# A change to a kernel

A Trainium2 kernel in raw Bass. Each change is traced through the code before it is run; then its result is given, and at the end why.

## The inputs

From the reference program:

~~~python
D_MODEL = 1024
BATCH = 1
SEQ = 256
DEPTH = 1
DEC_BATCH = 8
DEC_SEQ = 8
PAST_LEN = 2048
PAGE_SIZE = 128
N_META = 16
HEAD_DIM = 64
A_WIDTH = D_MODEL // 2
A_HEADS = A_WIDTH // HEAD_DIM
B_WIDTH = D_MODEL // 2
B_HEADS = B_WIDTH // HEAD_DIM
W_LORA = 64
A_LORA = 64
G_LORA = 128
A_PROJ = 3 * A_WIDTH + W_LORA + A_LORA + G_LORA
B_PROJ = 3 * B_WIDTH + B_HEADS
P_TOTAL = A_PROJ + B_PROJ + 2 * D_MODEL
N_GROUPS = 4
EXP_PER_GROUP = 8
N_EXPERTS = N_GROUPS * EXP_PER_GROUP
TOP_K_IN_GROUP = 2
EXPERT_FF = D_MODEL // 4
Q_BLOCK = 128
RMS_EPS = 1e-6
GN_EPS = 64e-5
NEG_INF = -1e30
kernel_name = 'rwkv7_fox_gated_hier_moe_step'
~~~

The reference program's inputs, by name, type and shape:

~~~text
x_prompt: float32 [1, 256, 1024]
x_sample: float32 [8, 8, 1024]
cache_k: float32 [1, 160, 128, 8, 64]
cache_v: float32 [1, 160, 128, 8, 64]
cache_logf: float32 [1, 160, 128, 8]
state_rwkv: float32 [1, 8, 8, 64, 64]
state_shift: float32 [1, 8, 1792]
page_table: int32 [8, 16]
meta_tokens: float32 [16, 1024]
ln1_w: float32 [1, 1024]
w_in: float32 [1, 1024, 5384]
rwkv_mu: float32 [1, 1792]
rwkv_w0: float32 [1, 512]
rwkv_w2: float32 [1, 64, 512]
rwkv_a0: float32 [1, 512]
rwkv_a2: float32 [1, 64, 512]
rwkv_g2: float32 [1, 128, 512]
rwkv_k_k: float32 [1, 512]
rwkv_k_a: float32 [1, 512]
rwkv_r_k: float32 [1, 8, 64]
rwkv_lnx_w: float32 [1, 512]
rwkv_lnx_b: float32 [1, 512]
fox_q_norm: float32 [1, 64]
fox_k_norm: float32 [1, 64]
fox_f_bias: float32 [1, 8]
proj_a: float32 [1, 512, 1024]
proj_b: float32 [1, 512, 1024]
w_out: float32 [1, 1024, 1024]
ln2_w: float32 [1, 1024]
router_grp: float32 [1, 1024, 4]
router_exp: float32 [1, 1024, 32]
exp_w1: float32 [1, 32, 1024, 256]
exp_w3: float32 [1, 32, 1024, 256]
exp_w2: float32 [1, 32, 256, 1024]
ln_f: float32 [1024]
~~~

## The kernel

This version passes the check below. Parts that the changes do not touch are left out, as marked.

~~~python
# ... lines 1 to 3 stand in the diff
from contextlib import ExitStack
DM, SEQ, NMETA, HD = 1024, 256, 16, 64
DB, DS = 8, 8
PAGE, NPAGES = 128, 16
AW = BW = DM // 2
NH = AW // HD
NPAIR = NH // 2
LORA, GL = 64, 128
AP_ = 3 * AW + 2 * LORA + GL
NG, EPG, FF = 4, 8, 256
NE = NG * EPG
LP = NMETA + SEQ
NS = DB * DS
T = LP + NS
P = 128
KT = DM // P
ROWS = [P, P, T - 2 * P]
NT = len(ROWS)
ATILES = AP_ // P
ZC = 1 + LP + DB * (1 + DS)
TW = NT * P
CH = 32
LAST = LP % CH
NCH = LP // CH + 1
DECAY = math.exp(-0.5)
RMS_EPS, GN_EPS, NEG = 1e-6, 64e-5, -1e30
SLOTS, SLOT = 8, 2048
CAP = 32
QE = P // CAP
NQD = NE // QE
# ... lines 34 to 44 left out
class Ring:
    def __init__(self):
        self.fills = [0] * SLOTS
class Space:
    def __init__(self, tensor, lo, hi):
        self.t, self.at, self.hi = tensor, lo, hi
    def __call__(self, *shape, parts=P):
        n = math.prod(shape)
        assert self.at + n <= self.hi, (self.at, n, self.hi)
        v = self.t[0:parts, self.at:self.at + n]
        self.at += n
        if len(shape) > 1:
            names = [f"d{i}" for i in range(len(shape))]
            v = v.rearrange(f"p ({' '.join(names)}) -> p {' '.join(names)}",
                            **{a: s for a, s in zip(names[1:], shape[1:])})
        return v
def bc(ap, axis, n):
    shape = list(ap.shape)
    return ap.unsqueeze(axis).broadcast_to(shape[:axis] + [n] + shape[axis:])
def build(nc, A, O):
    f32, i32 = mybir.dt.float32, mybir.dt.int32
    ALU, ACT, AX = mybir.AluOpType, mybir.ActivationFunctionType, mybir.AxisListType
    add, sub, mult, vmax, vmin = ALU.add, ALU.subtract, ALU.mult, ALU.max, ALU.min
    ctx = ExitStack()
    sems = {}
    def S(name):
        if name not in sems:
            sems[name] = nc.alloc_semaphore(name=name)
        return sems[name]
    def retire():
        old = [n for n in sems if not n.startswith("slot_full")]
        nc.clear_and_free_semaphores([sems.pop(n) for n in old])
        nc.all_engine_barrier()
    with ctx:
        NF = 53000
        arena = ctx.enter_context(nc.sbuf_tensor("arena", [P, NF], f32))
        pt_row = ctx.enter_context(nc.sbuf_tensor("pt_row", [1, DB * NPAGES], i32))
# ... lines 82 to 88 stand in the diff
        headones = keep(P)
        tri_tok = keep(P)
        n_st, m_si = (keep(NT, CH) for _ in range(2))
        cm4 = keep(4)
        ident32 = keep(CH)
        prm = keep(NPRM)
        half_bc = keep(P)
        small = keep(256)
        mark_x = keep.at
        xnT = keep(KT, T)
        obT = keep(NPAIR, T)
        q_all = keep(DB, NPAIR, 2 * DS)
        knT = keep(NPAIR, NS)
        newmask = keep(DB, NH, DS, parts=DS)
# ... lines 103 to 109 stand in the diff
        za = sp1(ATILES, ZC)
        zb = sp1(NT, 3 * BW)
        qkT = sp1(2 * NPAIR, T)
        lf = sp1(NT, NH)
        causal01 = sp1(NT, LP)
        addmask = sp1(NT, LP)
        selneg = sp1(NH, P, parts=NH)
        cT = sp1(LP, parts=NH)
        mark1 = sp1.at
        xt = sp1(NT, DM)
        mark_xn = sp1.at
        xn = sp1(NT, DM)
        lnb = sp1(DM)
        prm_rows = sp1(P)
        qkn = sp1(2, HD)
        fb = sp1(NH)
        wf = sp1(KT, NH)
        shift_tm = sp1(AP_, parts=DB)
        cn_tm = sp1(NH)
        cn8 = sp1(DB, NH, parts=DS)
        shift_out = sp1(AP_, parts=1 + DB)
        lft = sp1(4, NT, NH)
        junk = xn
        ss, ms, rt, rstd = (small[:, i * NT:(i + 1) * NT] for i in range(4))
        s16 = [sp1(NT, 2 * NH) for _ in range(4)]
        sq = xt
        spf = Space(arena, mark_xn, mark_xn + NT * DM)
        fp, fpT = spf(2, 3, P), spf(2, 3, P)
        fm, fmT = spf(LP), spf(NT, P)
        qm = spf(NPAIR, 2 * NMETA)
        selm = spf(P, parts=NH)
        rep16 = spf(P, parts=NMETA)
        fnm, fsum, frs = (spf(2, 2) for _ in range(3))
        mnm, msum, mrs = (spf(1) for _ in range(3))
        UNITS = [(g, e) for g in range(NPAIR) for e in range(2)]
        NU = len(UNITS)
        vcol = lambda h: slice(2 * BW + h * HD, 2 * BW + (h + 1) * HD)
        PW = [P, P, NMETA]
        f_st, f_si = (sp1(NT, P) for _ in range(2))
        cmg = sp1(P // DS)
        A_vs = O["v_s"].rearrange("(b t) n -> b t n", t=DS)
        def page_numbers(sp, s, b):
            return [sp.value_load(pt_row[0:1, bass.ds(b * NPAGES + 4 * (s % 4) + n, 1)], min_val=0,
                                  max_val=A["ck"].shape[0] - 1) for n in range(4)]
        def load_pages(sp, s, pages):
            src = A["ck"] if s < 4 else A["cv"]
            for n in range(4):
                sp.dma_start(slot[s][:, n * BW:(n + 1) * BW],
                             src[bass.ds(pages[n], 1)].rearrange("a p n -> (a p) n")).then_inc(full[s], 16)
        gates_dram = nc.dram_tensor("gates_dram", (2 * (DM // P), P, T), f32, kind="Internal").ap()
        NGT = 2 * (DM // P)
        GT_PRE, GT_LEVELS, GT_PAIRS = 6, 10, 12
        stage = [arena[:, NF - (2 - i) * T:NF - (1 - i) * T] for i in range(2)]
        def merge_load(n):
            return A["w_proj"][n] if n < 4 else A["w_out"][n - 4]
        def gate_mm(pe, j, b, ks):
            n, a = divmod(j, 2)
            if a == 0 and ks[0] == 0:
                pe.wait_ge(full[n], first_fill[n])
            w = slot[n].rearrange("p (k a n) -> p k a n", k=KT, a=2)
# ... lines 170 to 177 stand in the diff
        first_fill = [16 * (2 + (s in aslots)) if s < 6 else 32 for s in range(SLOTS)]
        with nc.Block("proj") as block:
            @block.sync
            def _(sp):
                sp.dma_start(xt[0:NMETA, 0, :], A["meta"]).then_inc(S("x_in0"), 16)
                sp.dma_start(xt[NMETA:P, 0, :], A["xp"][0:P - NMETA, :]).then_inc(S("x_in0"), 16)
                sp.dma_start(xt[:, 1, :], A["xp"][P - NMETA:2 * P - NMETA, :]).then_inc(S("x_in1"), 16)
                sp.dma_start(xt[0:NMETA, 2, :], A["xp"][2 * P - NMETA:SEQ, :]).then_inc(S("x_in2"), 16)
                sp.dma_start(xt[NMETA:ROWS[2], 2, :], A["xs"]).then_inc(S("x_in2"), 16)
                sp.dma_start(lnb, ln_row[0, :].partition_broadcast(P)).then_inc(S("ln_in"), 16)
                for c, pair in enumerate(zslots):
                    for half, s in enumerate(pair):
                        sp.dma_start(slot[s], A["w_zb"][c, half]).then_inc(full[s], 16)
                for c, s in enumerate(aslots):
                    if s < 6:
                        sp.wait_ge(S("zb_ps"), 3 * (s // 2) + 3)
                    sp.dma_start(slot[s], A["w_za"][c]).then_inc(full[s], 16)
                for s in (5, 6, 7, 0, 1, 2, 3, 4):
                    if s == 5:
                        sp.wait_ge(S("zb_ps"), 9)
                    else:
                        sp.wait_ge(S("za_ps"), 2 * aslots.index(s) + 2)
                    sp.dma_start(slot[s], A["w_gate"][s]).then_inc(full[s], 16)
                sp.wait_ge(S("pt_in"), 32)
            @block.gpsimd
            def _(pool):
                ch = Chain(pool, S("pool_self"))
                def mask(ap, pattern, op, fill, basev, cmul):
                    ch(nc.gpsimd.affine_select(out=ap, in_=ap, compare_op=op, fill=fill, base=basev,
# ... lines 207 to 362 left out
            def _(pe):
# ... lines 364 to 383 left out
                for c, pair in enumerate(zslots):
                    for s in pair:
                        ring.fills[s] += 1
                        pe.wait_ge(full[s], 16 * ring.fills[s])
# ... lines 388 to 404 left out
                def za_tile(j):
                    s = aslots[j // 2]
                    if j % 2 == 0:
                        ring.fills[s] += 1
                        pe.wait_ge(full[s], 16 * ring.fills[s])
# ... lines 410 to 611 left out
        sp3 = Space(arena, base + ATILES * ZC, NF)
        low = Space(arena, base, base + ATILES * ZC)
# ... lines 614 to 830 left out
        sp4 = Space(arena, mark3, NF)
# ... lines 832 to 841 left out
        scaled = Space(arena, mark_bv, sp4.at)(2, 2, TW)
        sv = Space(arena, mark_bv, sp4.at)
# ... lines 844 to 846 left out
        fin = Space(arena, mark_qb, mark_nn)
# ... lines 848 to 850 left out
        snew = [Space(arena, mark_nn, mark_nn + DB * HD)(DB, HD), fin(DB, HD)]
# ... lines 852 to 1243 left out
        low = Space(arena, base, base + ATILES * ZC)
# ... lines 1245 to 1247 left out
        sp5 = Space(arena, base + ATILES * ZC + NPAIR * T, NF)
# ... lines 1249 to 1254 left out
        qs = Space(arena, base, base + ATILES * ZC)(DB, 2 * NH, 32)
# ... lines 1256 to 1258 left out
        pre = Space(arena, mark_pp, sp5.at)
# ... lines 1260 to 1269 left out
        after = sp5(P)
        assert mark3 <= mark_const
        ovs = Space(arena, mark3, NF)(T)
# ... lines 1273 to 1367 left out
        vneed = lambda b, m: (vpool[m], 64 * b) if b else (full[4 + m], first_fill[4 + m] + 64)
# ... lines 1369 to 1373 left out
        gsb = Space(arena, base + ATILES * ZC + NPAIR * T, NF)(NGT, T)
        gates_in = nc.alloc_semaphore(name="gates_in")
        with nc.Block("cache") as block:
            @block.sync
            def _(sp):
                for b in range(1, DB):
                    for m in range(4):
# ... lines 1381 to 1383 left out
                        for n in range(4):
                            page_load(sp, page_part(slot[m], n), A["ck"], pages[n], full[m])
                sp.wait_ge(S("sco_ps"), DB - 1)
                sp.dma_start(gsb, gates_dram.rearrange("j p t -> p j t")).then_inc(gates_in, 16)
                for n in range(4):
                    sp.wait_ge(S("kT_done"), 4 * (DB - 1) + n + 1)
                    sp.dma_start(slot[n], merge_load(n)).then_inc(full[n], 16)
                for n in range(4, SLOTS):
                    sp.wait_ge(S("pv_ps"), 4 * (DB - 1) + n - 3)
                    sp.dma_start(slot[n], merge_load(n)).then_inc(full[n], 16)
# ... lines 1394 to 1535 left out
            def _(dve):
                ch = Chain(dve, S("cache_dve"))
                def turn_keys(b, m):
                    dve.wait_ge(full[m], kneed(b, m))
# ... lines 1540 to 1585 left out
                    if b:
                        scale_out(b - 1)
                    dve.wait_ge(S("exp_done"), 5 * b + 5)
                    ch(nc.vector.tensor_reduce(rs[:, b % 2:b % 2 + 1], sums, AX.X, add))
                    dve.sem_inc(S("sums_used"), 1)
                    ch(nc.vector.reciprocal(rs[:, b % 2:b % 2 + 1], rs[:, b % 2:b % 2 + 1]))
                    if b < DB - 1:
                        turn_keys(b + 1, 2)
                    if b:
                        keep_out(b - 1)
                    if b < DB - 1:
                        turn_keys(b + 1, 3)
                        turn_bias(b + 1)
                scale_out(DB - 1)
                keep_out(DB - 1)
        retire()
        sp6 = Space(arena, base + ATILES * ZC + NPAIR * T, NF)
        h2 = sp6(NT, DM)
        mark6 = sp6.at
        sp6.at += NGT * T - NT * DM
        mT = sp6(KT, T)
        xt6 = sp6(NT, DM)
        tga, tgb = (sp6(2, T) for _ in range(2))
        mfills = [f + 16 for f in cache_fills]
        ND = DM // P
        with nc.Block("merge") as block:
            @block.sync
            def _(sp):
                sp.dma_start(xt6[0:NMETA, 0, :], A["meta"]).then_inc(S("xr_in"), 16)
                sp.dma_start(xt6[NMETA:P, 0, :], A["xp"][0:P - NMETA, :]).then_inc(S("xr_in"), 16)
# ... lines 1616 to 1621 stand in the diff
            @block.tensor
            def _(pe):
                for d in range(ND):
                    b0 = 2 * (d % 4)
                    n = d // 2
                    if d % 2 == 0:
                        pe.wait_ge(full[n], mfills[n])
                    if d >= 4:
                        pe.wait_ge(S("tg_sb"), 2 * (d - 4) + 2)
                    w = slot[n].rearrange("p (d a k n) -> p d a k n", d=2, a=2, k=4)
                    for a, src in enumerate((gate, obT)):
                        for k in range(4):
                            mm = nc.tensor.matmul(bank[b0 + a][:, 0:T], w[:, d % 2, a, k, :], src[:, k, :],
                                                  start=(k == 0), stop=(k == 3))
                        mm.then_inc(S("mg_ps"), 1)
                pe.wait_ge(S("m_ready"), ND - 1)
                for k in range(KT):
                    n = 4 + k // 2
                    if k % 2 == 0:
                        pe.wait_ge(full[n], mfills[n])
                    if k == KT - 1:
                        pe.wait_ge(S("m_ready"), ND)
                    w = slot[n].rearrange("p (k n) -> p k n", k=2)
                    for i, r in enumerate(ROWS):
                        for half in range(2):
                            mm = nc.tensor.matmul(bank[2 * i + half][0:r, :], mT[:, k, i * P:i * P + r],
                                                  w[:, k % 2, half * 512:(half + 1) * 512],
                                                  start=(k == 0), stop=(k == KT - 1))
                            if k == KT - 1:
                                mm.then_inc(S("ho_ps"), 1)
# ... lines 1652 to 1678 left out
                        dve.wait_ge(S("ho_ps"), 2 * i + half + 1)
                        nc.vector.tensor_tensor(h2[0:r, i, c], bank[2 * i + half][0:r, :], xt6[0:r, i, c], add)
        retire()
        sp7 = Space(arena, mark6, tail)
        x2 = sp7(NT, DM)
        x2T = xnT
        lnb2 = sp7(DM)
        wr = sp7(KT, NG + NE)
        lg = sp7(NT, NG + NE)
        desc = sp7(EPG)
        iot = sp7(P)
        tokmask = sp7(NT)
        ohg, w4, eg = (sp7(NT, NG) for _ in range(3))
        el = sp7(NT, NG, EPG)
        sel, sel2, w8, oh1, oh2, cw = (sp7(NT, EPG) for _ in range(6))
        gm, gs, gp, m1, m2, wm, e12, wa, wb, dtmp = (sp7(NT) for _ in range(10))
        pick1, pick2, pick, wexp, posm, dov = (sp7(NT, NG, EPG) for _ in range(6))
        dest = sp7(2, NT)
        tot, novf, novt, pbi, one32 = (sp7(NE) for _ in range(5))
        gop = sp7(MAXOV)
        gcmp = sp7(MAXOV, NE)
        mark7 = sp7.at
        ss, ms, rt, rstd = (small[:, i * NT:(i + 1) * NT] for i in range(4))
        jk = sp7(NT, DM)
        np_i = ctx.enter_context(nc.sbuf_tensor("np_i", [1, 1], i32))
        gop_i = ctx.enter_context(nc.sbuf_tensor("gop_i", [1, MAXOV], i32))
        with nc.Block("route") as block:
            @block.sync
            def _(sp):
# ... lines 1708 to 1714 stand in the diff
                ch = Chain(pool, S("route_pool"))
                for i in range(8):
                    ch(nc.gpsimd.memset(desc[:, i:i + 1], float(EPG - i)))
                ch(nc.gpsimd.iota(iot, pattern=[[1, P]], base=0, channel_multiplier=0,
                                  allow_small_or_imprecise_dtypes=True))
                ch(nc.gpsimd.memset(one32, 1.0))
                ch(nc.gpsimd.memset(tokmask, 1.0))
                for pat, b, m in (([[P, NT]], -NMETA, 1), ([[-P, NT]], T - 1, -1)):
                    ch(nc.gpsimd.affine_select(out=tokmask, in_=tokmask, compare_op=ALU.is_ge, fill=0.0, base=b,
                                               pattern=pat, channel_multiplier=m))
                pool.sem_inc(S("rconst"), 1)
            @block.scalar
            def _(act):
                act.wait_ge(S("rz"), 1)
                for i, n in enumerate(ROWS):
                    nc.scalar.activation(jk[0:n, i, :], h2[0:n, i, :], ACT.Square,
                                         accum_out=ss[0:n, i:i + 1]).then_inc(S("ss2"), 1)
                act.wait_ge(S("ms2"), 1)
                nc.scalar.activation(rt, ms, ACT.Sqrt).then_inc(S("rt2"), 1)
                for i, n in enumerate(ROWS):
                    act.wait_ge(S("x2T_ps"), 2 * i + 2)
                    nc.scalar.activation(x2T[:, 4:8, i * P:i * P + n],
                                         bank[2 * i + 1][:, :].rearrange("p (k t) -> p k t", k=4)[:, :, 0:n],
                                         ACT.Copy).then_inc(S("x2T_b"), 1)
                act.wait_ge(S("eg_in"), 1)
                nc.scalar.activation(eg, eg, ACT.Exp).then_inc(S("eg_out"), 1)
                act.wait_ge(S("e12_in"), 1)
                nc.scalar.activation(e12, e12, ACT.Exp).then_inc(S("e12_out"), 1)
            @block.tensor
# ... lines 1744 to 1772 left out
            def _(dve):
# ... lines 1774 to 1830 left out
                ch(TT(wb, wa, e12, mult))
                ch(TT(cw, oh1, bc(wa, 2, EPG), mult))
                ch(TT(w8, oh2, bc(wb, 2, EPG), mult))
                ch(TT(cw, cw, w8, add))
                ch(TT(wexp, bc(ohg, 3, EPG), bc(cw, 2, NG), mult))
                dve.wait_ge(S("cnt_ps"), 1)
                ch(STT(out=posm, in0=bank[7][:, 0:NT * NE].rearrange("p (i g e) -> p i g e", i=NT, g=NG), scalar=1.0,
                       in1=pick, op0=add, op1=mult))
                ch(TS(posm, posm, -1.0, None, add))
                ch(nc.vector.tensor_copy(tot, bank[7][:, NT * NE:(NT + 1) * NE]))
                ch(TS(novf, tot, float(CAP), None, ALU.is_gt))
                for k in range(1, NT):
                    ch(TS(novt, tot, float(CAP + k * P), None, ALU.is_gt))
                    ch(TT(novf, novf, novt, add))
                ch(nc.vector.tensor_tensor_scan(pbi, one32, novf, 0.0, mult, add))
                ch(TT(gcmp, bc(pbi, 1, MAXOV), bc(iot[:, 0:MAXOV], 2, NE), ALU.is_le))
                ch(TR(gop, gcmp, AX.X, add))
                ch(TS(gop, gop, float(NE - 1), None, vmin))
                ch(nc.vector.tensor_copy(gop_i[:, :], gop[0:1, :]))
                ch(TS(novt, pbi, 1.0, None, vmax))
                ch(nc.vector.tensor_copy(np_i[:, :], novt[0:1, NE - 1:NE]))
                ch(TT(novf, pbi, novf, sub))
                ch(TS(novf, novf, float(P), 1.0 - CAP, mult, add))
                fp = lambda a: a.rearrange("p i g e -> p i (g e)")
                ch(TS(dov, posm, float(CAP), None, ALU.is_ge))
                ch(TT(fp(el), fp(posm), bc(novf, 1, NT), add))
                ch(TT(dov, dov, el, mult))
                for n, pk in enumerate((pick1, pick2)):
                    ch(TT(el, dov, pk, mult))
# ... lines 1860 to 1866 stand in the diff
        sp9 = Space(arena, mark_x, base)
        xg = sp9(2, KT, P)
        gT = sp9(NT, P)
        sig, hid = sp9(FF), sp9(FF)
        hT = sp9(2, P)
        yg = sp9(DM)
# ... lines 1873 to 1891 stand in the diff
                            sp.wait_ge(S("o_free"), p + 1)
                            for part in range(3):
                                sp.dma_start(ow[part], A["w_exp"][bass.ds(e, 1), part]
                                             .rearrange("a p n -> (a p) n")).then_inc(ofull[part], 16)
            @block.tensor
            def _(pe):
                pe.sem_inc(S("o_free"), 1)
                def gather(dst, lhs_sel, name):
                    for half in range(2):
                        for k in range(4):
                            kk = 4 * half + k
                            for i in range(NT):
                                mm = nc.tensor.matmul(bank[half][:, k * P:(k + 1) * P], x2[:, i, kk * P:(kk + 1) * P],
                                                      lhs_sel[:, i, :], start=(i == 0), stop=(i == NT - 1))
                        mm.then_inc(S(name), 1)
                def gather_quad(q):
                    pe.wait_ge(S("gsel_ready"), q + 1)
                    if q:
                        pe.wait_ge(S("xg_sb"), 2 * q)
                    gather(xg[:, q % 2], gsel[:, q], "xg_ps")
                def hidden(q):
                    pe.wait_ge(S("xg_sb"), 2 * q + 2)
                    if q:
                        pe.wait_ge(S("hid_ready"), q)
# ... lines 1916 to 1924 stand in the diff
                                                  start=(k == 0), stop=(k == KT - 1))
                        if k % 4 == 3:
                            mm.then_inc(S(used[part]), 1)
                def scatter(q):
                    pe.wait_ge(S("gT_sb"), q + 1)
                    pe.wait_ge(S("yg_sb"), 2 * q + 2)
                    for i in range(NT):
                        for half in range(2):
                            m = 6 * q + 2 * i + half
                            if i:
                                pe.wait_ge(S("hacc"), m - 1)
                            nc.tensor.matmul(bank[6 + half][:, :], gT[:, i, :], yg[:, half * 512:(half + 1) * 512],
                                             start=True, stop=True).then_inc(S("ys_ps"), 1)
                def outputs(q):
                    pe.wait_ge(S("hid_ready"), q + 1)
                    if q:
                        pe.wait_ge(S("hT_sb"), q)
                    for f in range(2):
                        mm = nc.tensor.transpose(bank[3][:, f * P:(f + 1) * P], hid[:, f * P:(f + 1) * P], ident)
                    mm.then_inc(S("hT_ps"), 1)
                    pe.wait_ge(S("hT_sb"), q + 1)
                    if q:
                        pe.wait_ge(S("yg_sb"), 2 * q)
# ... lines 1948 to 1956 stand in the diff
                                                      start=(f == 0), stop=(f == 1))
                        mm.then_inc(S("y_ps"), 1)
                    mm = None
                    pe.wait_ge(S("gw_ready"), q + 1)
                    if q:
                        pe.wait_ge(S("hacc"), 6 * q)
                    for i in range(NT):
                        mm = nc.tensor.transpose(bank[6][:, i * P:(i + 1) * P], gselw[:, q % 2, i, :], ident)
                    mm.then_inc(S("gT_ps"), 1)
                def overflow(p):
                    pe.wait_ge(S("o_gsel"), p + 1)
                    gather(xg[:, 0], osel, "o_xg_ps")
                    for i in range(NT):
                        mm = nc.tensor.transpose(bank[6][:, i * P:(i + 1) * P], oselw[:, i, :], ident)
                    mm.then_inc(S("o_gT_ps"), 1)
# ... lines 1972 to 1978 stand in the diff
                    mm.then_inc(S("o_h_ps"), 1)
                    pe.wait_ge(S("o_hid"), p + 1)
                    for f in range(2):
# ... lines 1982 to 1988 stand in the diff
                                                  ow[2][:, f * DM + half * 512:f * DM + (half + 1) * 512],
                                                  start=(f == 0), stop=(f == 1))
                        mm.then_inc(S("o_y_ps"), 1)
                    pe.wait_ge(S("o_gT_sb"), p + 1)
                    pe.wait_ge(S("o_yg_sb"), p * 2 + 2)
                    for i in range(NT):
                        for half in range(2):
                            nc.tensor.matmul(bank[ybank[2 * i + half]][:, :], gT[:, i, :],
                                             yg[:, half * 512:(half + 1) * 512],
                                             start=True, stop=True).then_inc(S("o_ys_ps"), 1)
                    pe.wait_ge(S("o_done"), p + 1)
                    pe.sem_inc(S("o_free"), 1)
                gather_quad(0)
                for q in range(NQD):
                    hidden(q)
                    if q not in (OVQ - 1, NQD - 1):
                        gather_quad(q + 1)
                    if q not in (0, OVQ):
# ... lines 2007 to 2018 stand in the diff
                def halves(src, dst, wait, done, v):
                    for half in range(2):
                        act.wait_ge(S(wait), v + half + 1)
                        nc.scalar.activation(dst(half), bank[src + half][:, :], ACT.Copy).then_inc(S(done), 1)
                xgh = lambda b: lambda half: xg[:, b, 4 * half:4 * half + 4, :].rearrange("p k s -> p (k s)")
                ygh = lambda half: yg[:, half * 512:(half + 1) * 512]
                def quad_xg(q):
                    if q >= 2:
                        act.wait_ge(S(used[1]), q - 1)
                    halves(0, xgh(q % 2), "xg_ps", "xg_sb", 2 * q)
                def overflow(p):
                    halves(0, xgh(0), "o_xg_ps", "o_xg_sb", p * 2)
                    act.wait_ge(S("o_gT_ps"), p + 1)
                    nc.scalar.activation(gT, bank[6][:, 0:NT * P].rearrange("p (i t) -> p i t", i=NT), ACT.Copy)\
                        .then_inc(S("o_gT_sb"), 1)
                    act.wait_ge(S("o_h_ps"), p + 1)
                    nc.scalar.activation(sig, bank[2][:, 0:FF], ACT.Sigmoid).then_inc(S("o_sig"), 1)
                    act.wait_ge(S("o_hT_ps"), p + 1)
                    nc.scalar.activation(hT.rearrange("p f t -> p (f t)"), bank[3][:, 0:FF], ACT.Copy)\
                        .then_inc(S("o_hT_sb"), 1)
                    halves(4, ygh, "o_y_ps", "o_yg_sb", p * 2)
                quad_xg(0)
                for q in range(NQD):
                    act.wait_ge(S(used[1]), q + 1)
                    if q:
                        act.wait_ge(S("hid_ready"), q)
                    nc.scalar.activation(sig, bank[2][:, 0:FF], ACT.Sigmoid).then_inc(S("sig_ready"), 1)
                    if q not in (OVQ - 1, NQD - 1):
                        quad_xg(q + 1)
                    act.wait_ge(S("hT_ps"), q + 1)
                    if q:
                        act.wait_ge(S("y_ps"), 2 * q)
                    nc.scalar.activation(hT.rearrange("p f t -> p (f t)"), bank[3][:, 0:FF], ACT.Copy)\
                        .then_inc(S("hT_sb"), 1)
                    if q:
                        act.wait_ge(S("ys_ps"), 6 * q)
                    halves(4, ygh, "y_ps", "yg_sb", 2 * q)
                    act.wait_ge(S("gT_ps"), q + 1)
# ... lines 2057 to 2067 stand in the diff
                flat = lambda a, e4: a.rearrange("p i g e -> p i (g e)")[:, :, e4]
                def select(q):
                    e4 = slice(QE * q, QE * (q + 1))
                    v = gsel[:, q].rearrange("p i (e s) -> p i e s", e=QE)
                    ch(nc.vector.tensor_tensor(v, bc(bc(iot[:, 0:CAP], 1, QE), 1, NT), bc(flat(posm, e4), 3, CAP),
                                               ALU.is_equal))
                    dve.sem_inc(S("gsel_ready"), 1)
                def weigh(q):
                    e4 = slice(QE * q, QE * (q + 1))
                    v = gsel[:, q].rearrange("p i (e s) -> p i e s", e=QE)
                    vw = gselw[:, q % 2].rearrange("p i (e s) -> p i e s", e=QE)
                    if q >= 2:
                        dve.wait_ge(S("gT_ps"), q - 1)
                    ch(nc.vector.tensor_tensor(vw, v, bc(flat(wexp, e4), 3, CAP), mult))
                    dve.sem_inc(S("gw_ready"), 1)
                def accumulate(q):
                    if q:
                        dve.wait_ge(S("hacc"), 6 * q)
                    for i, r in enumerate(ROWS):
                        for half in range(2):
                            c = slice(half * 512, (half + 1) * 512)
# ... lines 2089 to 2095 stand in the diff
                    ch(nc.vector.tensor_tensor(oselw, osel, bc(wa, 2, P), mult))
                    ch(nc.vector.tensor_tensor(osel, osel, otmp, add))
                    ch(nc.vector.tensor_tensor(otmp, otmp, bc(wb, 2, P), mult))
# ... lines 2099 to 2104 stand in the diff
                    for i, r in enumerate(ROWS):
                        for half in range(2):
                            c = slice(half * 512, (half + 1) * 512)
                            dve.wait_ge(S("o_ys_ps"), p * 6 + 2 * i + half + 1)
# ... lines 2109 to 2114 stand in the diff
                    weigh(q)
                    dve.wait_ge(S("sig_ready"), q + 1)
                    if q:
                        dve.wait_ge(S("hT_ps"), q)
                    ch(nc.vector.tensor_tensor(hid, bank[2][:, 0:FF], sig, mult))
                    nc.vector.tensor_tensor(hid, hid, bank[2][:, FF:2 * FF], mult).then_inc(S("hid_ready"), 1)
# ... lines 2121 to 2126 stand in the diff
                        before, per = ch.n, 18
                        with dve.Fori(0, n_pass) as p:
                            ch.n, ch.at = 0, p * per + before
                            overflow(p)
                            assert ch.n == per, ch.n
                        ch.at, ch.n = n_pass * per + before, 0
                accumulate(NQD - 1)
        retire()
        with nc.Block("final") as block:
            @block.sync
            def _(sp):
                sp.dma_start(lnb2, ln_row[2, :].partition_broadcast(P)).then_inc(S("lnf_in"), 16)
                sp.wait_ge(S("y_ready"), 1)
                sp.dma_start(O["y_p"][0:P - NMETA, :], x2[NMETA:P, 0, :]).then_inc(S("y_out"), 16)
                sp.wait_ge(S("y_ready"), 2)
                sp.dma_start(O["y_p"][P - NMETA:2 * P - NMETA, :], x2[:, 1, :]).then_inc(S("y_out"), 16)
                sp.wait_ge(S("y_ready"), 3)
                sp.dma_start(O["y_p"][2 * P - NMETA:SEQ, :], x2[0:NMETA, 2, :]).then_inc(S("y_out"), 16)
                sp.dma_start(O["y_s"], x2[NMETA:ROWS[2], 2, :]).then_inc(S("y_out"), 16)
                sp.wait_ge(S("y_out"), 64)
            @block.scalar
            def _(act):
                for i, n in enumerate(ROWS):
                    nc.scalar.activation(jk[0:n, i, :], h2[0:n, i, :], ACT.Square,
                                         accum_out=ss[0:n, i:i + 1]).then_inc(S("ss3"), 1)
                act.wait_ge(S("ms3"), 1)
                nc.scalar.activation(rt, ms, ACT.Sqrt).then_inc(S("rt3"), 1)
            @block.vector
            def _(dve):
                ch = Chain(dve, S("final_dve"))
# ... lines 2157 to 2164 left out
def kernel(**inputs):
    import numpy as _np
    import concourse.bacc as _bacc
    from concourse import mybir as _mybir
    from concourse.bass_utils import run_bass_kernel_spmd as _run
# ... lines 2170 to 2180 left out
    w13 = _np.concatenate([w1, w3], 3).transpose(0, 2, 1, 3).reshape(NE, P, 2, SLOT).transpose(0, 2, 1, 3)
    w2 = x["exp_w2"][0].reshape(NE, 2, P, DM).transpose(0, 2, 1, 3).reshape(NE, 1, P, SLOT)
    rows = [x["rwkv_mu"], x["rwkv_w0"], x["rwkv_a0"], x["rwkv_k_k"], x["rwkv_k_a"], x["rwkv_r_k"],
            x["rwkv_lnx_w"], x["rwkv_lnx_b"]]
    arrays = {
        "xp": x["x_prompt"][0], "xs": x["x_sample"].reshape(NS, DM), "meta": x["meta_tokens"],
        "w_zb": w_zb.reshape(3, 2, P, SLOT), "w_za": w_za.reshape(ATILES // 2, P, SLOT),
        "w_f": w_in[:, AP_ + 3 * BW:g0].reshape(KT, P, NH).transpose(1, 0, 2),
        "w_gate": w_gate.reshape(DM // P, P, SLOT), "w_proj": w_proj.reshape(DM // (2 * P), P, SLOT),
        "w_out": x["w_out"][0].reshape(4, 2, P, DM).transpose(0, 2, 1, 3).reshape(4, P, SLOT),
# ... lines 2191 to 2224 left out
~~~

## The check

Each version is built for the chip and then run in the instruction-level simulator with its race detector on. The run must end, and the outputs must be finite and agree with the reference within bounds. A version can fail by a data race, a semaphore race, a deadlock, NaN or inf, wrong values, a read of memory that it has not written, or a refusal by the build. The simulator fills memory that was never written with NaN and refuses most reads of bytes that still belong to an earlier tile.

## Change 1, to the kernel above

~~~diff
--- before.py
+++ after.py
@@ -1,3 +1,4 @@
+import itertools
 import math
 import concourse.bass as bass
 from concourse import mybir
@@ -82,7 +83,7 @@
         pt_col = ctx.enter_context(nc.sbuf_tensor("pt_col", [P, 1], i32))
         bank = [ctx.enter_context(nc.psum_tensor(f"bank{i}", [P, 512], f32)) for i in range(8)]
         slot = [arena[:, i * SLOT:(i + 1) * SLOT] for i in range(SLOTS)]
-        full = [S(f"slot_full{i}") for i in range(SLOTS + 7)]
+        full = [S(f"slot_full{i}") for i in range(SLOTS + 8)]
         keep = Space(arena, SLOTS * SLOT, NF)
         ident = keep(P)
         ones = keep(P)
@@ -103,7 +104,7 @@
         base = keep.at
         tail = NF - 4 * SLOT
         wslot = slot + [arena[:, base + i * SLOT:base + (i + 1) * SLOT] for i in range(3)]
-        wslot += [arena[:, tail + i * SLOT:tail + (i + 1) * SLOT] for i in range(4)]
+        wslot += [arena[:, tail + i * SLOT:tail + (i + 1) * SLOT] for i in (0, 1, 2, 3, -1)]
         assert 3 * SLOT <= ATILES * ZC + NPAIR * T
         ln_row = A["ln_rows"]
         sp1 = Space(arena, base, NF)
@@ -170,8 +171,12 @@
             for k in ks:
                 mm = nc.tensor.matmul(bank[b][:, 0:T], w[:, k, a, :], xnT[:, k, :], start=(k == 0), stop=(k == KT - 1))
             return mm
+        QUAD, FIRST = 3 * QE, len(wslot)
+        def load_slot(q, part, j):
+            n = QUAD * q + QE * part + j
+            return n if n < FIRST else (n - FIRST) % QUAD
         def expert_load(sp, q, part, j):
-            s = QE * part + j
+            s = load_slot(q, part, j)
             sp.dma_start(wslot[s], A["w_exp"][QE * q + j, part]).then_inc(full[s], 16)
         zslots = [(0, 1), (2, 3), (4, 5)]
         aslots = [6, 7, 0, 1, 2, 3, 4]
@@ -1616,6 +1621,9 @@
                 sp.dma_start(xt6[:, 1, :], A["xp"][P - NMETA:2 * P - NMETA, :]).then_inc(S("xr_in"), 16)
                 sp.dma_start(xt6[0:NMETA, 2, :], A["xp"][2 * P - NMETA:SEQ, :]).then_inc(S("xr_in"), 16)
                 sp.dma_start(xt6[NMETA:ROWS[2], 2, :], A["xs"]).then_inc(S("xr_in"), 16)
+                expert_load(sp, 0, 2, QE - 1)
+                for j in range(QE):
+                    expert_load(sp, 1, 0, j)
                 for j in range(QE):
                     sp.wait_ge(S("mg_ps"), 4 * j + 4)
                     expert_load(sp, 0, 0, j)
@@ -1708,7 +1716,7 @@
                 sp.dma_start(lnb2, ln_row[1, :].partition_broadcast(P)).then_inc(S("ln2_in"), 16)
                 sp.dma_start(wr, A["w_r"]).then_inc(S("wr_in"), 16)
                 for part in (1, 2):
-                    for j in range(QE):
+                    for j in range(QE if part < 2 else QE - 1):
                         expert_load(sp, 0, part, j)
             @block.gpsimd
             def _(pool):
@@ -1860,7 +1868,7 @@
                     ch(TR(dest[:, n, :], fp(el), AX.X, add))
                 ch(TS(dest, dest, -1.0, None, add))
         retire()
-        sp8 = Space(arena, mark7, tail)
+        sp8 = Space(arena, mark7, tail - SLOT)
         gsel = sp8(NQD, NT, P)
         gselw = sp8(2, NT, P)
         otmp = sp8(NT, P)
@@ -1873,19 +1881,27 @@
         osel, oselw = (sp9(NT, P) for _ in range(2))
         ofull = full[12:15]
         ow = wslot[12:15]
-        efills = [mfills[s] if s < SLOTS else 0 for s in range(3 * QE)]
+        efills = [mfills[s] if s < SLOTS else 0 for s in range(len(wslot))]
+        order = list(itertools.product(range(NQD), range(3), range(QE)))
+        def filled(q, part, j):
+            n = order.index((q, part, j))
+            s = load_slot(q, part, j)
+            return full[s], efills[s] + 16 * sum(load_slot(*order[m]) == s for m in range(n + 1))
+        def freed(q, part, j):
+            n = order.index((q, part, j))
+            pq, pp_, _ = [order[m] for m in range(n) if load_slot(*order[m]) == load_slot(q, part, j)][-1]
+            return (S(used[pp_]), pq + 1) if pp_ < 2 else (S("y_ps"), 2 * pq + 2)
         OVQ = 3
         used = ("w13a_used", "w13b_used")
         ybank = (0, 1, 2, 3, 6, 7)
         with nc.Block("moe") as block:
             @block.sync
             def _(sp):
-                for q in range(1, NQD):
-                    for part in range(3):
-                        sp.wait_ge(S(used[part] if part < 2 else "y_ps"), q if part < 2 else 2 * q)
-                        for j in range(QE):
-                            expert_load(sp, q, part, j)
-                    if q == OVQ - 1:
+                for q, part, j in order[FIRST:]:
+                    sp.wait_ge(*freed(q, part, j))
+                    expert_load(sp, q, part, j)
+                    if (q, part, j) == (OVQ - 1, 2, QE - 1):
+                        sp.wait_ge(S(used[0]), 2)
                         n_pass = sp.value_load(np_i[0:1, 0:1], min_val=1, max_val=MAXOV)
                         with sp.Fori(0, n_pass) as p:
                             e = sp.value_load(gop_i[0:1, bass.ds(p, 1)], min_val=0, max_val=NE - 1)
@@ -1916,9 +1932,9 @@
                     for k in range(KT):
                         part = k // 4
                         for j in range(QE):
-                            s = QE * part + j
+                            s = load_slot(q, part, j)
                             if k % 4 == 0:
-                                pe.wait_ge(full[s], efills[s] + 16 * (q + 1))
+                                pe.wait_ge(*filled(q, part, j))
                             mm = nc.tensor.matmul(bank[2][j * CAP:(j + 1) * CAP, :],
                                                   xg[:, q % 2, k, j * CAP:(j + 1) * CAP],
                                                   wslot[s][:, (k % 4) * 512:(k % 4 + 1) * 512],
@@ -1948,9 +1964,9 @@
                     for half in range(2):
                         for f in range(2):
                             for j in range(QE):
-                                s = 2 * QE + j
+                                s = load_slot(q, 2, j)
                                 if half == 0 and f == 0:
-                                    pe.wait_ge(full[s], efills[s] + 16 * (q + 1))
+                                    pe.wait_ge(*filled(q, 2, j))
                                 mm = nc.tensor.matmul(bank[4 + half][j * CAP:(j + 1) * CAP, :],
                                                       hT[:, f, j * CAP:(j + 1) * CAP],
                                                       wslot[s][:, f * DM + half * 512:f * DM + (half + 1) * 512],
@@ -1972,7 +1988,7 @@
                     pe.wait_ge(S("o_xg_sb"), p * 2 + 2)
                     for k in range(KT):
                         if k % 4 == 0:
-                            pe.wait_ge(ofull[k // 4], p * 16 + 16)
+                            pe.wait_ge(ofull[k // 4], p * 16 + 32)
                         mm = nc.tensor.matmul(bank[2][:, :], xg[:, 0, k, :],
                                               ow[k // 4][:, (k % 4) * 512:(k % 4 + 1) * 512],
                                               start=(k == 0), stop=(k == KT - 1))
@@ -1982,7 +1998,7 @@
                         mm = nc.tensor.transpose(bank[3][:, f * P:(f + 1) * P], hid[:, f * P:(f + 1) * P], ident)
                     mm.then_inc(S("o_hT_ps"), 1)
                     pe.wait_ge(S("o_hT_sb"), p + 1)
-                    pe.wait_ge(ofull[2], p * 16 + 16)
+                    pe.wait_ge(ofull[2], p * 16 + 32)
                     for half in range(2):
                         for f in range(2):
                             mm = nc.tensor.matmul(bank[4 + half][:, :], hT[:, f, :],
@@ -2007,12 +2023,12 @@
                         scatter(q - 1)
                     outputs(q)
                     if q == OVQ - 1:
+                        gather_quad(q + 1)
                         scatter(q)
                         pe.wait_ge(S("hacc"), 6 * q + 6)
                         n_pass = pe.value_load(np_i[0:1, 0:1], min_val=1, max_val=MAXOV)
                         with pe.Fori(0, n_pass) as p:
                             overflow(p)
-                        gather_quad(q + 1)
                 scatter(NQD - 1)
             @block.scalar
             def _(act):
@@ -2057,11 +2073,11 @@
                     nc.scalar.activation(gT, bank[6][:, 0:NT * P].rearrange("p (i t) -> p i t", i=NT), ACT.Copy)\
                         .then_inc(S("gT_sb"), 1)
                     if q == OVQ - 1:
+                        quad_xg(q + 1)
                         act.wait_ge(S("ys_ps"), 6 * q + 6)
                         n_pass = act.value_load(np_i[0:1, 0:1], min_val=1, max_val=MAXOV)
                         with act.Fori(0, n_pass) as p:
                             overflow(p)
-                        quad_xg(q + 1)
             @block.vector
             def _(dve):
                 ch = Chain(dve, S("moe_dve"))
@@ -2089,7 +2105,7 @@
                             dve.wait_ge(S("ys_ps"), 6 * q + 2 * i + half + 1)
                             nc.vector.tensor_tensor(h2[0:r, i, c], h2[0:r, i, c], bank[6 + half][0:r, :], add)\
                                 .then_inc(S("hacc"), 1)
-                def overflow(p):
+                def overflow_rows():
                     for i in range(NT):
                         ch(nc.vector.tensor_scalar(osel[:, i, :], iot, dest[:, 0, i:i + 1], None, ALU.is_equal))
                         ch(nc.vector.tensor_scalar(otmp[:, i, :], iot, dest[:, 1, i:i + 1], None, ALU.is_equal))
@@ -2099,6 +2115,7 @@
                     ch(nc.vector.tensor_tensor(oselw, oselw, otmp, add))
                     dve.sem_inc(S("o_gsel"), 1)
                     ch(nc.vector.tensor_scalar(dest, dest, float(-P), None, add))
+                def overflow(p):
                     dve.wait_ge(S("o_sig"), p + 1)
                     ch(nc.vector.tensor_tensor(hid, bank[2][:, 0:FF], sig, mult))
                     nc.vector.tensor_tensor(hid, hid, bank[2][:, FF:2 * FF], mult).then_inc(S("o_hid"), 1)
@@ -2109,6 +2126,7 @@
                             ch(nc.vector.tensor_tensor(h2[0:r, i, c], h2[0:r, i, c],
                                                        bank[ybank[2 * i + half]][0:r, :], add))
                     dve.sem_inc(S("o_done"), 1)
+                    overflow_rows()
                 for q in range(NQD):
                     select(q)
                 for q in range(NQD):
@@ -2121,6 +2139,7 @@
                     if q not in (0, OVQ):
                         accumulate(q - 1)
                     if q == OVQ - 1:
+                        overflow_rows()
                         accumulate(q)
                         dve.wait_ge(S("hacc"), 6 * q + 6)
                         n_pass = dve.value_load(np_i[0:1, 0:1], min_val=1, max_val=MAXOV)
~~~

### Trace

1. Hunks in order.
- `import itertools`.
- `full` grows to 16 semaphores.
- `wslot` gains entry 15 at `tail - SLOT`.
- `load_slot`: QUAD=12, FIRST=16; load n goes to slot n for n<16, else (n-16)%12.
- merge SP: new loads (0,2,3) into wslot[11] and (1,0,0..3) into wslot[12..15], with no wait.
- route SP: drops (0,2,3).
- `sp8` ends at `tail - SLOT`.
- `efills` covers 16 slots; `filled` and `freed` are new.
- moe SP: one wait per load; `used[0] >= 2` before the overflow loop.
- PE `hidden`/`outputs`: new slots and waits.
- PE overflow: `ofull` waits become p*16+32.
- PE `gather_quad(3)` and ACT `quad_xg(3)` move before the overflow loop (banks 0, 1, `xg[:, 1]`).
- DVE `overflow_rows` is split off, called once before the loop and at the end of each trip (`osel`, `oselw`, `otmp`, `dest`, `o_gsel`).

2. Addresses, in fp32 words. keep starts at 16384. Constants: ident, ones, headones, tri_tok, half_bc 640; n_st, m_si 192; cm4 4; ident32 32; small 256. That gives 1124 plus NPRM, whose line is left out. T=336: xnT 2688, obT 1344, q_all 512, knT 256, newmask 512, sum 5312. So base = 22820+NPRM. ZC=345, ATILES*ZC=4830, NPAIR*T=1344, so sp6 starts at 28994+NPRM. tail = 53000-8192 = 44808. wslot[15] = [42760,44808) and wslot[11] = [44808,46856).

3. gsb is 16*336 = 5376, so mT starts at 34370+NPRM. mT 2688, xt6 3072 and tga/tgb 1344 end at 41474+NPRM. This clears 42760 when NPRM is at most 1286; `prm` holds the rows of eight parameter arrays transposed, and `prm_rows = sp1(P)` is 128 wide. Cache-phase buffers in that area lie behind the barrier in `retire()`. The `gates_in` DMA fills gsb, which ends at 34370+NPRM. The merge block is clear of the new slot.

4. Does route's sp7 reach wslot[15]? It still runs to `tail`, and the (1,0,3) DMA is waited on only in moe. mark6 = 32066+NPRM. Sizes: x2 3072, lnb2 1024, wr 288, lg 108, desc 8, iot 128, tokmask 3, 36, el 96, 144, 30, 576, dest 6, 160, then gop and gcmp 33*MAXOV. The fixed part sums to 5679, so mark7 = 37745+NPRM+33*MAXOV. `jk` ends at 40817+NPRM+33*MAXOV. The margin to 42760 is 1943 words (7772 bytes) less NPRM and 33*MAXOV. MAXOV is left out; it indexes `iot[:, 0:MAXOV]`. A value near 36 takes 1188 words and leaves 755 for NPRM.

5. Does sp8 fit? gsel 3072, gselw 768 and otmp 384 sum to 4224 words (16896 bytes). From mark7 the room is 42760-37745 = 5015 words (20060 bytes). The assert holds if NPRM+33*MAXOV ≤ 791 words (3164 bytes). Each overflow pass covers 128 rows, and at most 640 routed picks spread over experts above CAP=32 give at most about 19 passes, 627 words. Both constants are left out, so the printed lines show no refusal but cannot exclude one. If this bound holds, step 4 holds too.

6. First fills, n=0..15. n=0..3 come from the merge loop, n=4..10 from route (part 1 j 0..3, part 2 j 0..2), n=11..15 from merge. Each is loaded once. `full` survives `retire`. `filled(1,0,0)` = full[12] at 0+16. `filled(0,1,0)` = mfills[4]+16, as before.

7. Refills. n=16 (1,1,0) goes to slot 0 after (0,0,0), waiting `w13a_used` ≥ 1. n=20 (1,2,0) goes to slot 4 after part 1 of q=0, waiting `w13b_used` ≥ 1. n=24 (2,0,0) goes to slot 8 after (0,2,0), waiting `y_ps` ≥ 2. n=28 (2,1,0) goes to slot 0 after (1,1,0), waiting `w13b_used` ≥ 2. n=32 (2,2,0) goes to slot 4 after (1,2,0), waiting `y_ps` ≥ 4. n=36 (3,0,0) goes to slot 8 after (2,0,0), waiting `w13a_used` ≥ 3. n=95 (7,2,3): 79%12 = slot 7 after n=83 (6,2,3), waiting `y_ps` ≥ 14. The `used` increment sits on the last matmul (j=3, k%4==3) and `y_ps` reaches 2q+2 on the last output matmul. The Trainium skill's page "TensorE: Matmul & The Clock Gate" states that matmuls end in program order, so these waits cover all readers. Each slot has its own semaphore with one DMA in flight, and `filled` counts n=28 as efills[0]+48.

8. Is there a cycle? hidden(1) part 1 needs n=16, which needs only hidden(0). outputs(1) needs n=20, again hidden(0). hidden(2) needs outputs(0) and hidden(1). outputs(2) needs outputs(1). Every wait points backwards. The SP overflow loop follows n=35, and its `o_free` ≥ 1 is set at PE start. Loads from n=36 follow the loop and hidden(3) follows PE's loop, so nothing inside the loop needs them.

9. Overflow slots 12..14. Their readers (1,0,0..2) finish at `w13a_used` = 2, and `sp.wait_ge(S(used[0]), 2)` orders the overwrite. full[12..14] stand at 16, so trip p completes at 16+16(p+1) = p*16+32, which matches. Slot 15 is never refilled.

10. The moved `gather_quad(3)` writes banks 0, 1 after `xg_sb` ≥ 6. ACT's `quad_xg(3)` waits `w13b_used` ≥ 2, then writes `xg[:, 1]`; overflow uses `xg[:, 0]`. Does overflow(0)'s gather overwrite banks 0, 1 before ACT has copied them? PE waits `hacc` ≥ 18 and `o_gsel` ≥ 1, and neither chain passes through `xg_sb`. scatter(2) waits `gT_sb` ≥ 3 and `yg_sb` ≥ 6, both incremented by ACT before `quad_xg(3)` in its stream. DVE's `accumulate(2)` waits only `ys_ps` and its earlier `hacc`. `overflow_rows` precedes it and waits on nothing from ACT.

11. The `gather` body has no wait of its own. `gather_quad` guards the banks with `pe.wait_ge(S("xg_sb"), 2 * q)`, but `overflow` opens with only `pe.wait_ge(S("o_gsel"), p + 1)`. Before the change the last ACT reads of banks 0, 1 were `quad_xg(2)`, covered by hidden(2)'s `xg_sb` ≥ 6. Now ACT's copies that raise `xg_sb` to 7 and 8 are first waited on in hidden(3), after the loop. `n_pass` is at least 1 (`TS(novt, pbi, 1.0, None, vmax)`), so the gather always runs. PE's write of banks 0 and 1 in overflow(0) is unordered against ACT's reads in `quad_xg(3)`. In time ACT probably finishes first, since the six scatter/accumulate steps lie between, but no semaphore states it. The Trainium skill's page "PSUM — Partial Sum Buffer" treats a PE write beside a ScalarE read of one bank as a collision.

12. Remaining DVE change. The pre-loop `overflow_rows` is counted in `before`, and each trip still holds the same 18 chained ops. The in-loop rewrite of `osel`/`oselw` comes after the `o_ys_ps` waits, which follow PE's gather and transposes in program order. `o_gsel` reaches p+1 before trip p. `dest` steps by -128 once per call, and the final extra call is unused. `otmp` is in sp8, written only by DVE.

13. Weighing. The sp8 assert would stop the build first, but it rests on unprinted constants and plausible values fit. The slot rotation, counts and overflow weights close on the lines quoted. The missing order between `quad_xg(3)`'s reads of banks 0, 1 and overflow(0)'s gather matmuls is present on every run and has no happens-before edge. The forecast is a data race on PSUM reported at the first overflow gather.

Verdict before the run: it fails with a data race (chance of passing: 14 in 100).

### Result

The version failed with a data race.

~~~text
PsumBankConflict: PSUM bank conflict (core 0): PE WRITE(bank0) and the earlier Activation READ(bank0) both use PSUM bank 0, partitions 0-31, and nothing orders them: the earlier instruction is Activation instruction #287 and engine PE is only synchronized with Activation instructions through #286.
Prior Instruction I-10063 : ACT Activation wait:S[xg_ps]>=7 out=[dt.float32@arena_set+18574:[[53000, 128], [1, 512]]] in=[dt.float32@bank0_set:[[512, 128], [1, 512]], 0, 1, 0] func=ActivationFunctionType.Copy  update:S[xg_sb]++1
Current Instruction I-9414 :  PE Matmult wait:S[o_gsel]>=R[PE_tmp_9411] out=[dt.float32@bank0_set:[[512, 128], [1, 128]]] in=[dt.float32@arena_set+21774:[[53000, 128], [1, 128]], dt.float32@arena_set+32108:[[53000, 128], [1, 128]]] start_tensor_calc=True stop_tensor_calc=False tile_size=(128, 128) tile_position=(0, 0) 
~~~

## Trying a fix

Steps 10 and 11 already found this: bank 0, ACT `#287` (`xg_ps` ≥ 7) is the first copy of `quad_xg(3)`, and the Matmult waiting on `o_gsel` opens overflow(0)'s gather. PE knows ACT only through #286. The loop needs `xg_sb` ≥ 8 first, which covers bank 1 too.

~~~diff
--- before.py
+++ after.py
@@ -2027,4 +2027,5 @@
                         scatter(q)
                         pe.wait_ge(S("hacc"), 6 * q + 6)
+                        pe.wait_ge(S("xg_sb"), 2 * q + 4)
                         n_pass = pe.value_load(np_i[0:1, 0:1], min_val=1, max_val=MAXOV)
                         with pe.Fori(0, n_pass) as p:
~~~

At q = 2 the added wait is for 8, the count after both copies of `quad_xg(3)`, so both bank reads precede the loop. It cannot deadlock: ACT makes those copies before its own loop, needing only `xg_ps` 7 and 8 and `w13b_used` 2, all issued earlier by PE. Banks 2 to 7 have earlier waits. The remaining risk is a fault hidden behind this one, in the reordered overflow or the left-out lines. Chance of passing: 90 in 100.

The patched version passed the check.

The run confirms that this one wait ends the reported race and hides no second fault in the check; the patched version was not run on a chip. It cures the fault and keeps all of the change, giving up only the start of PE's loop before both copies have ended. The forecast's "needing only" is too narrow: ACT also passes `gT_ps` ≥ 3 first, though `scatter(2)` already waits for the `gT_sb` increment that follows.

## Why change 1 failed

The rule comes from the message: accesses of two engines to one PSUM bank and quadrant must be ordered, directly or through a chain. Before the change `quad_xg(3)` followed the loop, and `hidden(2)`'s wait for `xg_sb` ≥ 6 covered the last copies. The Trainium skill's page "PSUM — Partial Sum Buffer" says that such an overlap raises a collision error and corrupts reads, so a chip would be harmed if ACT lagged; likely it finishes first.

The trace in hindsight. Steps 10 and 11 decided it, before the run. Step 10 is true only of the function's own lines in "`overflow_rows` precedes it and waits on nothing from ACT": DVE reaches it after `dve.wait_ge(S("sig_ready"), q + 1)`, an ACT increment to 3, raised before `quad_xg(3)`, so the finding stands. Step 2's sizes follow the printed `keep` lines, and the message bears its sums out: the matmul reads `x2` at 32108, which is 32066 plus an NPRM of 42, and with the same NPRM the copy's output `xg[:, 1]` falls at 17508 + 42 + 1024 = 18574, as printed. Steps 3 to 5 rested on left-out NPRM and MAXOV and on a guess at `prm`. The build ran, so the `sp8` assert held, and the patched version passes with the slot layout and rotation unchanged.

To carry over. When a producer and its PSUM evacuation are moved ahead of a loop that reuses the same banks, list the waits before the loop's first matmul and check that one is ordered after the moved copies, by their own count or by a later increment that proves them complete, such as one on a later compute instruction of the same engine; a guard kept in a wrapper such as `gather_quad` does not cover another caller of `gather`.
